# A change to a kernel

A Trainium2 kernel in Tile for eight cores. Each change is traced through the code before it is run; then its result is given, and at the end why.

## The inputs

From the reference program:

~~~python
D_MODEL = 1024
BATCH = 1
SEQ = 1024
DEPTH = 2
HEAD_DIM = 64
N_HEADS_GDN = D_MODEL // 2 // HEAD_DIM
N_HEADS_RWKV = D_MODEL // 2 // HEAD_DIM
W_GDN = N_HEADS_GDN * HEAD_DIM
W_RWKV = N_HEADS_RWKV * HEAD_DIM
CONV_WIDTH = 4
GDN_CHUNK = 64
RWKV_DECAY_LORA = 64
RWKV_ICLR_LORA = 64
RWKV_GATE_LORA = 128
RWKV_GN_EPS = 64e-5
RWKV_IN = 3 * W_RWKV + RWKV_DECAY_LORA + RWKV_ICLR_LORA + RWKV_GATE_LORA
AB_IN = 4 * W_GDN + 2 * N_HEADS_GDN + RWKV_IN
AB_SPLITS = [3 * W_GDN, 4 * W_GDN, 4 * W_GDN + N_HEADS_GDN, 4 * W_GDN + 2 * N_HEADS_GDN]
RWKV_SPLITS = [W_RWKV, 2 * W_RWKV, 3 * W_RWKV, 3 * W_RWKV + RWKV_DECAY_LORA,
               3 * W_RWKV + RWKV_DECAY_LORA + RWKV_ICLR_LORA]
N_HEADS_RET = 8
RET_KEY_DIM = D_MODEL // N_HEADS_RET
RET_VAL_DIM = 2 * RET_KEY_DIM
W_RET_V = N_HEADS_RET * RET_VAL_DIM
RET_IN = 2 * D_MODEL + 2 * W_RET_V
RET_SPLITS = [D_MODEL, 2 * D_MODEL, 2 * D_MODEL + W_RET_V]
RET_CHUNK = 128
RET_GN_EPS = 1e-6
D_FF = 4 * D_MODEL
~~~

The reference program's inputs, by name, type and shape, before any split over the cores:

~~~text
x: bfloat16 [1, 1024, 1024]
norm_mix_pre: bfloat16 [2, 1024]
norm_mix_post: bfloat16 [2, 1024]
norm_mlp_pre: bfloat16 [2, 1024]
norm_mlp_post: bfloat16 [2, 1024]
mlp_w_up: bfloat16 [2, 1024, 4096]
mlp_w_down: bfloat16 [2, 4096, 1024]
ab_w_in: bfloat16 [1, 1024, 3856]
gdn_conv_w: bfloat16 [1, 4, 1536]
gdn_a_log: bfloat16 [1, 8]
gdn_dt_bias: bfloat16 [1, 8]
gdn_norm_w: bfloat16 [1, 64]
rwkv_mu: bfloat16 [1, 1792]
rwkv_w0: bfloat16 [1, 512]
rwkv_w2: bfloat16 [1, 64, 512]
rwkv_a0: bfloat16 [1, 512]
rwkv_a2: bfloat16 [1, 64, 512]
rwkv_g2: bfloat16 [1, 128, 512]
rwkv_k_k: bfloat16 [1, 512]
rwkv_k_a: bfloat16 [1, 512]
rwkv_r_k: bfloat16 [1, 8, 64]
rwkv_ln_w: bfloat16 [1, 512]
rwkv_ln_b: bfloat16 [1, 512]
ab_w_out: bfloat16 [1, 1024, 1024]
ret_w_in: bfloat16 [1, 1024, 6144]
ret_gn_w: bfloat16 [1, 2048]
ret_w_out: bfloat16 [1, 2048, 1024]
~~~

## The kernel

This version passes the check below. Parts that the changes do not touch are left out, as marked.

~~~python
import numpy as np
import ml_dtypes
from concourse import mybir
import concourse.bass as bass
from concourse.kernels.custom_comms import mesh
F32 = mybir.dt.float32
BF = mybir.dt.bfloat16
A = mybir.AluOpType
AF = mybir.ActivationFunctionType
AX = mybir.AxisListType
GROUPS = [list(range(8))]
EM5 = float(np.exp(-0.5))
# ... lines 13 to 25 left out
def _consts():
# ... lines 27 to 30 left out
    ident = np.eye(128)
# ... lines 32 to 50 left out
        perm[2 * j + 1, 2 * j] = -1.0
        perm[2 * j, 2 * j + 1] = 1.0
    bits["perm"] = perm
    bits["caus"] = (i[:, None] <= i[None, :])
    off, o, arrs = {}, 0, []
    for k, v in bits.items():
        v = np.asarray(v, np.float32)
        off[k] = (o, o + v.shape[1])
        o += v.shape[1]
        arrs.append(v)
    cb = np.concatenate(arrs, 1).astype(ml_dtypes.bfloat16)
    sel = np.zeros((8, 8 * 128))
    for n in range(8):
        sel[n, n * 128:(n + 1) * 128] = 1.0
# ... lines 65 to 75 stand in the diff
    th = (np.arange(1024, dtype=np.float32)[None, :] * ang[:, None]).astype(np.float64)
    cs = np.repeat(np.cos(th), 2, 0)
    sn = np.repeat(np.sin(th), 2, 0)
    rope = np.concatenate([cs, sn], 1)
    lg = np.log1p(-np.exp2(-5.0 - np.arange(8)))
# ... lines 81 to 87 stand in the diff
    V, S, G, PE = nc.vector, nc.scalar, nc.gpsimd, nc.tensor
    cn, off = _consts()
    cd = {k: nc.inline_tensor(v, name="cst_" + k) for k, v in cn.items()}
    rope_d, gam_d = cd["rope"], cd["gam"]
    pid = nc.sync.partition_id()
    out_d = outs[0]
    strict, last = [False], {}
    def hold(fn):
        def call(*args, **kw):
            i = fn(*args, **kw)
            if strict[0]:
                e = i.ins.engine
                if e in last:
                    order(i, last[e])
                last[e] = i
            return i
        return call
    TT, TS, STT, CP, RED, CPR = [hold(f) for f in (V.tensor_tensor, V.tensor_scalar, V.scalar_tensor_tensor, V.tensor_copy, V.tensor_reduce, V.copy_predicated)]
    MM, TR = hold(PE.matmul), hold(PE.transpose)
    SC, SACT, STAB = hold(S.copy), hold(S.activation), hold(S.preload_act_table_set)
    GT, GTS, GCP = hold(G.tensor_tensor), hold(G.tensor_scalar), hold(G.tensor_copy)
    DMA = nc.sync.dma_start
    def after(dma, inst):
        tc.add_manual_dep(dma.ins, inst.ins.name, mybir.DependencyInfo(mybir.DependencyClass.Sync, mybir.DependencyReason.DATA), reason="keep the queue free")
    NOSYNC = mybir.DependencyInfo(mybir.DependencyClass.NoSync, mybir.DependencyReason.DATA)
    def order(a, b):
        tc.add_manual_dep(a.ins, b.ins.name, NOSYNC, reason="issue order")
    tab_now, tab_users = [], []
    def ACT(out, in_, func, **kw):
        i = SACT(out, in_, func, **kw)
        if func in (AF.Ln, AF.Exp, AF.Silu, AF.Tanh):
            if tab_now:
                tc.add_manual_dep(i.ins, tab_now[-1].ins.name, NOSYNC, reason="table set")
            tab_users.append(i)
        return i
    def table(name):
        p = STAB(name)
        for u in tab_users:
            tc.add_manual_dep(p.ins, u.ins.name, NOSYNC, reason="table set")
        tab_users.clear()
        tab_now.append(p)
    LNEXP, SILU = "natural_log_exp_and_others", "silu_and_others"
    from contextlib import ExitStack
    with ExitStack() as es:
        CP_ = es.enter_context(tc.sbuf_pool(name="cst", bufs=1))
        RG = es.enter_context(tc.sbuf_pool(name="ring", bufs=6))
        psx = ExitStack()
        psp = [psx.enter_context(tc.psum_pool(name="ps0", bufs=2))]
        def ps32(tag="pa"):
            return psp[0].tile([128, 512], F32, tag=tag, name="L%d_" % __import__("sys")._getframe(1).f_lineno)
        def ps16(tag="pa"):
            return psp[0].tile([128, 1024], BF, tag=tag, name="L%d_" % __import__("sys")._getframe(1).f_lineno)
        cb = CP_.tile([128, cn["cb"].shape[1]], BF, name="cb")
        identt = CP_.tile([128, 128], BF, name="identt")
        ident = identt[:]
        def C(k):
            return cb[:, off[k][0]:off[k][1]]
        mh = CP_.tile([128, 16], F32, name="mh")
        G.memset(mh[:], -0.5)
        eps6 = CP_.tile([128, 1], F32, name="eps6")
# ... lines 148 to 157 left out
        def ring(src, gate=None):
# ... lines 159 to 174 left out
        def rstd(P, ss, np_=128, n=1, scale=1.0 / 1024, eps=None, name="rst"):
# ... lines 176 to 185 left out
        def fl(t):
            return t.rearrange("p a b -> p (a b)")
# ... lines 188 to 192 left out
        def post(P, f, wpost, scl):
            ss = P.tile([128, 2], F32, name="jss")
            tmp = P.tile([128, 1024], F32, name="jtmp")
            for i in range(2):
                sq = P.tile([128, 512], BF, name="jsq", tag="jsc", bufs=2)
# ... lines 198 to 210 left out
        def junction(P, f, wpost, hin, scl, wpre):
# ... lines 212 to 230 left out
            sq = P.tile([128, 1024], BF, name="jsq2")
# ... lines 232 to 261 left out
            return f
        with tc.sbuf_pool(name="m0", bufs=1) as P:
            esG = ExitStack()
            PG = esG.enter_context(tc.sbuf_pool(name="m0g", bufs=1))
            PB = esG.enter_context(tc.sbuf_pool(name="m0b", bufs=1))
            esA = ExitStack()
            PA = esA.enter_context(tc.sbuf_pool(name="m0a", bufs=1))
            PEr = esA.enter_context(tc.sbuf_pool(name="m0e", bufs=1))
            rA = RG.tile([128, 2, 8, 4, 128], BF, tag="ring", name="rgA")
            rB = RG.tile([128, 8192], BF, tag="ring", name="rgB")
            rC = RG.tile([128, 8192], BF, tag="ring", name="rgC")
            uTh0 = [rA[:, i] for i in range(2)]
            cols = {}
            def carve(t, n):
# ... lines 276 to 285 stand in the diff
            g2 = carve(rC, 512)
            wr = ins["ab_w_in"][0].rearrange("(k p) c -> p k c", p=128)
            xf = ins["x"][0]
            nc.scalar.dma_start(out=ident, in_=cd["id"][:, :])
            nrow = carve(rC, 128)[0:32]
            nc.scalar.dma_start(out=nrow[0:16], in_=ins["norm_mix_pre"].rearrange("l (k p) -> (l k) p", p=128))
            nc.scalar.dma_start(out=nrow[16:32], in_=ins["norm_mlp_pre"].rearrange("l (k p) -> (l k) p", p=128))
            mu = PA.tile([128, 4], BF, name="mu")
            mud = ins["rwkv_mu"].rearrange("o c -> c o")
            with nc.allow_non_contiguous_dma("small columns"):
                nc.scalar.dma_start(out=mu[:, 2:4], in_=ins["rwkv_mu"][0, 1536:1792].rearrange("(a p) -> p a", p=128))
            x8 = carve(rC, 1024)[0:8]
            oh = PA.tile([8, 1], BF, name="oh")
            DMA(out=xown[:], in_=xf[bass.ds(pid * 128, 128), :])
            DMA(out=x8, in_=xf.rearrange("(n t) d -> n t d", t=128)[:, 127, :])
            with nc.allow_non_contiguous_dma("one column"):
                DMA(out=oh[:], in_=cd["prev"][bass.ds(pid, 1), :, :].rearrange("o a b -> (o a) b"))
# ... lines 303 to 314 stand in the diff
            rows = P.tile([128, 6, 64], BF, name="rows")
            colc = P.tile([128, 5], F32, name="colc")
            sel = P.tile([128, 8 * 128], BF, name="sel")
            G.memset(sel[:], 0.0)
            late_loads = []
            def wload(T, j, o):
                return DMA(out=win[T][:, :, j * 64:(j + 1) * 64], in_=wr[:, :, bass.ds(pid * 64 + o, 64)])
            DMA(out=winl, in_=wr[:, :, 3600:3856])
            DMA(out=w2p[0:64, 0, :], in_=ins["rwkv_w2"][0])
            DMA(out=w2p[64:128, 1, :], in_=ins["rwkv_a2"][0])
# ... lines 325 to 356 stand in the diff
            for nm in ("norm_mix_post", "norm_mlp_post"):
                wn[nm, 0] = bcrow(CP_, ins[nm][0], 1024, "%s%d" % (nm, 0), nc.sync)
            def rb(i, n=8):
                return rows[:, i, :].unsqueeze(1).to_broadcast([128, n, 64])
            def cb3(ap, n=8):
                return ap.unsqueeze(2).to_broadcast([128, n, 64])
            wcol = CP_.tile([128, 4, 8], BF, name="wcol")
            p = ps16("pb")
            PE.transpose(p[:, 0:32], nrow, ident[0:32, 0:32])
            CP(wcol[:].rearrange("p a b -> p (a b)"), p[:, 0:32])
            def norm_rows(x, np_, nm):
                sqd = PA.tile([128, 1024], BF, name="sqd")
                ss = PA.tile([128, 2], F32, name="xss", bufs=2)
                ACT(sqd[0:np_, 0:512], x[:, 0:512], AF.Square, accum_out=ss[0:np_, 0:1])
                STT(out=sqd[0:np_, 512:1024], in0=x[:, 512:1024], scalar=1.0, in1=x[:, 512:1024], op0=A.mult, op1=A.mult, accum_out=ss[0:np_, 1:2])
# ... lines 372 to 379 left out
            def proj_mm(T, pp, kh_, h):
                m = MT_[T]
                for k in range(4 * kh_, 4 * kh_ + 4):
                    i = MM(pp[h][0:m, :], lhsT=win[T][:, k, :], rhs=uTh0[k // 4][:, 4 * h:4 * h + 4, k % 4, :], start=(k == 0), stop=(k == 7))
                return i
            def proj_cp(T, pp):
                m = MT_[T]
                for h in range(2):
                    (CP if h == 0 else SC)(pc[T][0:m, 3 + 512 * h:515 + 512 * h], pp[h][0:m, :])
# ... lines 389 to 397 left out
            exchange([(uTh0[i].rearrange("p r k t -> p r (k t)"), uo[:, 4 * i:4 * i + 4].rearrange("p k t -> p (k t)")) for i in range(2)], repeat="R p f -> S p R f")
            u8 = norm_rows(x8, 8, 8)
            table(SILU)
            strict[0] = True
            uown = PA.tile([128, 8, 129], BF, name="uown", tag="xu", bufs=2)
            p = ps32("pb")
            for k in range(8):
                MM(p[:, k:k + 1], lhsT=u8[0:8, k * 128:(k + 1) * 128], rhs=oh[:], start=True, stop=True)
            uin = CP(uown[:, :, 1:129], uo[:])
            TT(out=uown[:, :, 0:1], in0=p[:, 0:8].unsqueeze(2), in1=wcol[:, 0, :].unsqueeze(2), op=A.mult)
            for d in late_loads:
                after(d, uin)
            p = ps32("pb")
            for j in range(2):
                for k in range(8):
# ... lines 413 to 420 stand in the diff
                STT(out=xs[:, j], in0=xs[:, j], scalar=mu[:, 2 + j:3 + j], in1=rp[:, j, 1:129], op0=A.mult, op1=A.add)
            lin = PA.tile([128, 128], BF, name="lin")
# ... lines 423 to 428 stand in the diff
            for j in range(2):
                p = ps32("pb")
                MM(p[:], lhsT=ones1[:], rhs=wa0[0:1, j, :], start=True, stop=False)
                MM(p[:], lhsT=lin[:], rhs=w2p[:, j, :], start=False, stop=True)
                dst = thf[:] if j == 0 else ls[:, :, 128:192]
                ACT(dst, p[:].rearrange("p (a b) -> p a b", b=64), AF.Tanh, scale=0.5)
            CP(ls[:, :, 0:64], thf[:])
            TT(out=ls[:, :, 64:128], in0=thf[:], in1=ls[:, :, 0:64], op=A.subtract)
# ... lines 437 to 450 stand in the diff
            gmB = PB.tile([128, 8, 128], BF, name="gmB")
            for t in (Xr, gmA, gmB):
                G.memset(t[:], 0.0)
            kv = P.tile([128, 8, 128], BF, name="kv")
# ... lines 455 to 461 stand in the diff
                    n = b * 4 + i
# ... lines 463 to 478 stand in the diff
            gate_inst = GTS(out=an[:], in0=ta, scalar1=-0.5, scalar2=-0.5, op0=A.mult, op1=A.add)
            am = PEr.tile([128, 8, 64], BF, name="am")
            GTS(out=am[:], in0=ta, scalar1=0.5, scalar2=-0.5, op0=A.mult, op1=A.add)
# ... lines 482 to 516 stand in the diff
            rt = PB.tile([128, 8, 64], BF, name="rt")
            kt = PEr.tile([128, 8, 64], BF, name="kt", tag="kkr")
            bt = PEr.tile([128, 8, 64], BF, name="bt", tag="sqr")
            kh = PB.tile([128, 8, 64], BF, name="kh")
# ... lines 521 to 585 stand in the diff
                Xd = PI.tile([128, 8, 128], BF, name="Xd", tag="Xd" + nm)
                for b in range(2):
                    TT(out=Xd[:, b * 4:b * 4 + 4], in0=Xall(b), in1=C("blk").unsqueeze(1).to_broadcast([128, 4, 128]), op=A.mult)
                cur = None
                for s in LVL:
                    p = ps32(tag)
                    for n in range(8):
                        MM(p[:, n * 32:n * 32 + 32], lhsT=Xd[:, n, :], rhs=id32 if cur is None else cur[:, n, :], start=True, stop=True)
                    Z = PI.tile([128, 8, 32], BF, name="Z", tag="Zi" + nm, bufs=2)
                    TT(out=Z[:], in0=p[:, 0:256].rearrange("p (a b) -> p a b", b=32), in1=C("lv%d" % s).unsqueeze(1).to_broadcast([128, 8, 32]), op=A.mult)
                    new = PI.tile([128, 8, 32], BF, name="Ui", tag="Ui" + nm, bufs=2)
                    if cur is None:
                        TT(out=new[:], in0=Z[:], in1=id32.unsqueeze(1).to_broadcast([128, 8, 32]), op=A.add)
# ... lines 599 to 607 left out
                    T = PI.tile([128, 8, 32], BF, name="Ti", tag="Ti" + nm, bufs=2)
# ... lines 609 to 615 left out
                for r in (slice(0, 32), slice(32, 64)):
                    G.tensor_copy(T64[r, :, r], T[r])
                p = ps32(tag)
                for n in range(8):
                    for r1 in (0, 64):
                        a, b = slice(r1, r1 + 32), slice(r1 + 32, r1 + 64)
                        MM(p[a, n * 32:n * 32 + 32], lhsT=X(n)[b, a], rhs=cur[b, n, :], start=True, stop=True, tile_position=(r1 + 32, r1))
                V1 = PI.tile([128, 8, 32], BF, name="V1", tag="Zi" + nm, bufs=2)
                for r1, cp in ((64, CP), (0, S.copy)):
                    cp(fl(V1[r1:r1 + 32]), p[r1:r1 + 32, 0:256])
                p = ps32(tag)
                for n in range(8):
                    for r1 in (0, 64):
                        a = slice(r1, r1 + 32)
                        MM(p[a, n * 32:n * 32 + 32], lhsT=T[a, n, :], rhs=V1[a, n, :], start=True, stop=True, tile_position=(r1, r1))
                    MM(p[32:64, 256 + n * 32:256 + n * 32 + 32], lhsT=V1[0:32, n, :], rhs=T[0:32, n, :], start=True, stop=True, tile_position=(0, 32))
# ... lines 632 to 638 stand in the diff
                for b, cp in ((0, CP), (1, S.copy)):
                    cp(fl(V2[:, b * 4:b * 4 + 4]), p[0:64, b * 256:b * 256 + 256])
                p = ps32(tag)
                for n in range(8):
                    o = slice(n * 64, n * 64 + 64)
                    MM(p[0:64, o], lhsT=T64[:, n, :], rhs=V2[:, n, :], start=True, stop=True)
# ... lines 645 to 723 stand in the diff
            to_cm(2, kt, CP)
            to_cm(1, rt, S.copy)
            for b in range(4):
                p = ps32("pb")
                for i in range(2):
                    n = b * 2 + i
                    MM(p[:, i * 256:(i + 1) * 256], lhsT=rcm[:, n, 2, :], rhs=fl(rcm[:, n, 0:2, :]), start=True, stop=True)
                V.copy_predicated(out=gmA[:, b * 2:b * 2 + 2].rearrange("p a b c -> p a (b c)"), mask=C("mrw").bitcast(u16)[:, 0:256].unsqueeze(1).to_broadcast([128, 2, 256]),
                                  data=p[:].rearrange("p (a b) -> p a b", b=256))
            p = ps32("pb")
            for n in range(8):
                MM(p[:, n * 64:(n + 1) * 64], lhsT=gmA[:, n, 0, :], rhs=vr[:, n, :], start=True, stop=True)
            S.copy(Rr[:, :, 64:128], p[:].rearrange("p (a b) -> p a b", b=64))
            for b in range(2):
                p = ps32("pb")
# ... lines 739 to 743 left out
            GT(out=kh[:], in0=kp[:], in1=e_ha[:], op=A.mult)
            GT(out=bh[:], in0=bn[:], in1=e_ha[:], op=A.mult)
            dgr = PB.tile([64, 8, 64], F32, name="dgr")
            GT(out=dgr[:], in0=identf.unsqueeze(1).to_broadcast([64, 8, 64]), in1=Dr[:].unsqueeze(2).to_broadcast([64, 8, 64]), op=A.mult)
            Rg = PB.tile([128, 8, 128], BF, name="Rg")
            qe = PB.tile([128, 8, 64], BF, name="qe")
            kd = PB.tile([128, 8, 64], BF, name="kd")
            gz = PB.tile([128, 8, 64], BF, name="gz")
            sb8 = PB.tile([128, 8], F32, name="sb8")
            TT(out=sb8[:], in0=es_[:, 0:8], in1=nbeta[:], op=A.mult)
            GT(out=Rg[:, :, 0:64], in0=kv[:, :, 0:64], in1=cb3(sb8[:]), op=A.mult)
            GT(out=Rg[:, :, 64:128], in0=kv[:, :, 64:128], in1=cb3(beta[:]), op=A.mult)
            GT(out=kd[:], in0=kv[:, :, 0:64], in1=cb3(es_[:, 8:16]), op=A.mult)
            dgg = PB.tile([64, 8, 64], F32, name="dgg")
            GT(out=dgg[:], in0=identf.unsqueeze(1).to_broadcast([64, 8, 64]), in1=bd[:].unsqueeze(2).to_broadcast([64, 8, 64]), op=A.mult)
# ... lines 759 to 775 stand in the diff
                    MM(p[:, i * 128:(i + 1) * 128], lhsT=gcm[:, 0, n, :], rhs=gcm[:, 1, n, :], start=True, stop=True)
                TT(out=fl(atT[:, b * 4:b * 4 + 4]), in0=p[:], in1=fl(Eu[:, b * 4:b * 4 + 4]), op=A.mult)
            GT(out=qe[:], in0=qz[:, :, 0:64], in1=cb3(es_[:, 16:24]), op=A.mult)
            GT(out=gz[:], in0=qz[:, :, 64:128], in1=rb(4), op=A.mult)
            rk1 = PEr.tile([128, 8, 64], BF, name="rk1", tag="sqr")
            GT(out=rk1[:], in0=r_, in1=kp[:], op=A.mult)
            GT(out=rk1[:], in0=rk1[:], in1=rb(5), op=A.mult)
            bon = PB.tile([128, 8], F32, name="bon")
            V.tensor_reduce(out=bon[:], in_=rk1[:], axis=AX.X, op=A.add)
            lwg = PB.tile([128, 8, 64], BF, name="lwg")
            tg = PB.tile([128, 8, 64], BF, name="tg")
            GT(out=lwg[:], in0=gate, in1=rb(2), op=A.mult)
            GT(out=tg[:], in0=vr[:], in1=cb3(bon[:]), op=A.mult)
            GT(out=tg[:], in0=tg[:], in1=rb(3), op=A.add)
# ... lines 790 to 1061 left out
~~~

## The check

Each version is built for the chip and then run in the instruction-level simulator with its race detector on. The run must end, and the outputs must be finite and agree with the reference within bounds. A version can fail by a data race, a semaphore race, a deadlock, NaN or inf, wrong values, a read of memory that it has not written, or a refusal by the build. The simulator fills memory that was never written with NaN and refuses most reads of bytes that still belong to an earlier tile. Tile gives a tile its slot at its first write; tiles of one tag take their slots in the order in which the code first writes them, while other ready work may be reordered; a deadlock over slots is found when the kernel is built.

## Change 1, to the kernel above

~~~diff
--- before.py
+++ after.py
@@ -65,11 +65,8 @@
     t = i
     colc = np.stack([-0.5 * EM5 * (t + 1), -0.5 * EM5 * t, 0.5 * EM5 * (t + 1),
                      -0.5 * EM5 * (127 - t), np.full(128, -0.5 * EM5 * 128)], 1).astype(np.float32)
-    bsel = np.zeros((8, 16, 2))
     prev = np.zeros((8, 8, 1))
     for p in range(8):
-        bsel[p, p, 0] = 1.0
-        bsel[p, 8 + p, 1] = 1.0
         if p:
             prev[p, p - 1, 0] = 1.0
     ang = (1.0 / (10000.0 ** np.linspace(0.0, 1.0, 64))).astype(np.float32)
@@ -81,7 +78,7 @@
     tt = np.arange(1024) + 1
     gam = np.concatenate([np.exp(lg[:, None] * tt), np.exp(-lg[:, None] * tt) * 128 ** -0.5], 1)
     bf = ml_dtypes.bfloat16
-    return dict(id=ident.astype(bf), cb=cb, sel=sel.astype(bf), colc=colc, bsel=bsel.astype(bf), prev=prev.astype(bf),
+    return dict(id=ident.astype(bf), cb=cb, sel=sel.astype(bf), colc=colc, prev=prev.astype(bf),
                 rope=rope.astype(bf), gam=gam.astype(bf)), off
 def kernel(tc, ins, outs):
     nc = tc.nc
@@ -276,10 +273,12 @@
                 o = cols.get(id(t), 0)
                 cols[id(t)] = o + n
                 return t[:, o:o + n]
-            MT_ = [128, 128, 128, 80]
+            MT_ = [128, 128, 128, 64]
             win = [carve(rB, 8 * m).rearrange("p (k m) -> p k m", m=m) for m in MT_]
             winl = carve(rB, 2048).rearrange("p (k m) -> p k m", m=256)
-            ls = carve(rB, 2048).rearrange("p (k m) -> p k m", m=256)
+            lsf = carve(rB, 2080)
+            ls = lsf.rearrange("p (k m) -> p k m", m=260)
+            wba = carve(rB, 128).rearrange("p (k m) -> p k m", m=16)
             pc = [carve(rC, 1028) for _ in range(4)]
             w2p = carve(rC, 1024).rearrange("p (a b) -> p a b", b=512)
             wa0 = carve(rC, 1024).rearrange("p (a b) -> p a b", b=512)
@@ -303,12 +302,11 @@
             ones1 = PA.tile([1, 128], BF, name="ones1")
             G.memset(ones1[:], 1.0)
             cw = PA.tile([128, 2, 4], BF, name="cw")
-            dg3 = PA.tile([128, 2, 66], BF, name="dg3")
+            dg3 = PA.tile([64, 2, 64], BF, name="dg3")
             dgc = PA.tile([128, 2, 4, 128], BF, name="dgc")
             dg2 = PA.tile([128, 2, 128], BF, name="dg2")
             G.memset(cw[:], 0.0)
             G.memset(cw[64:128, 1, 3:4], 1.0)
-            G.memset(dg3[:], 0.0)
             G.memset(w2p[64:128, 0, :], 0.0)
             G.memset(w2p[0:64, 1, :], 0.0)
             ab = P.tile([128, 2], BF, name="ab")
@@ -325,32 +323,31 @@
             DMA(out=wa0[0:1, 0, :], in_=ins["rwkv_w0"][:, :])
             DMA(out=wa0[0:1, 1, :], in_=ins["rwkv_a0"][:, :])
             DMA(out=g2, in_=ins["rwkv_g2"][0])
-            wload(2, 0, 2064)
-            wload(2, 1, 2576)
             LL = late_loads.append
+            DMA(out=wba, in_=wr[:, :, 2048:2064])
             with nc.allow_non_contiguous_dma("small columns"):
+                cwd = ins["gdn_conv_w"][0].rearrange("j c -> c j")
+                DMA(out=cw[0:64, 0, :], in_=cwd[bass.ds(pid * 64 + 512, 64), :])
+                DMA(out=cw[64:128, 0, :], in_=cwd[bass.ds(pid * 64 + 1024, 64), :])
+                DMA(out=cw[0:64, 1, :], in_=cwd[bass.ds(pid * 64, 64), :])
+                wload(0, 0, 512)
+                wload(0, 1, 1024)
                 DMA(out=mu[0:64, 0:1], in_=mud[bass.ds(pid * 64, 64), :])
                 DMA(out=mu[64:128, 0:1], in_=mud[bass.ds(pid * 64 + 512, 64), :])
-                LL(wload(3, 0, 3088))
-                LL(DMA(out=win[3][:, :, 64:80], in_=wr[:, :, 2048:2064]))
+                LL(wload(2, 0, 2064))
+                LL(wload(2, 1, 2576))
                 LL(DMA(out=cb[:], in_=cd["cb"][:, :]))
-                LL(DMA(out=mu[0:64, 1:2], in_=mud[bass.ds(pid * 64 + 1024, 64), :]))
-                LL(DMA(out=dg3[64:80, 1, 64:66], in_=cd["bsel"][bass.ds(pid, 1), :, :].rearrange("o a b -> (o a) b")))
+                LL(DMA(out=colc[:], in_=cd["colc"][:, :]))
                 LL(DMA(out=rows[:, 1, :], in_=ins["rwkv_k_a"][0].partition_broadcast(128)))
                 LL(DMA(out=rows[:, 0, :], in_=ins["rwkv_k_k"][0].partition_broadcast(128)))
-                LL(DMA(out=colc[:], in_=cd["colc"][:, :]))
-                LL(wload(0, 0, 512))
-                LL(wload(0, 1, 1024))
                 LL(DMA(out=ab[:, 0:1], in_=ins["gdn_a_log"][0].partition_broadcast(128)))
                 LL(DMA(out=ab[:, 1:2], in_=ins["gdn_dt_bias"][0].partition_broadcast(128)))
-                cwd = ins["gdn_conv_w"][0].rearrange("j c -> c j")
-                LL(DMA(out=cw[0:64, 0, :], in_=cwd[bass.ds(pid * 64 + 512, 64), :]))
-                LL(DMA(out=cw[64:128, 0, :], in_=cwd[bass.ds(pid * 64 + 1024, 64), :]))
-                LL(DMA(out=cw[0:64, 1, :], in_=cwd[bass.ds(pid * 64, 64), :]))
+                LL(DMA(out=sel[0:8], in_=cd["sel"][:, :]))
+                LL(DMA(out=sel[32:40], in_=cd["sel"][:, :]))
+                LL(DMA(out=mu[0:64, 1:2], in_=mud[bass.ds(pid * 64 + 1024, 64), :]))
+                LL(wload(3, 0, 3088))
             LL(wload(1, 0, 0))
             LL(wload(1, 1, 1536))
-            LL(DMA(out=sel[0:8], in_=cd["sel"][:, :]))
-            LL(DMA(out=sel[32:40], in_=cd["sel"][:, :]))
             for i, nm in ((2, "rwkv_ln_w"), (3, "rwkv_ln_b"), (4, "gdn_norm_w")):
                 LL(DMA(out=rows[:, i, :], in_=ins[nm][0].partition_broadcast(128)))
             LL(DMA(out=rows[:, 5, :], in_=ins["rwkv_r_k"][0, 0].partition_broadcast(128)))
@@ -413,8 +410,11 @@
                     MM(p[:, j * 256:j * 256 + 129], lhsT=winl[:, k, j * 128:(j + 1) * 128], rhs=uown[:, k, :], start=(k == 0), stop=(k == 7))
             rp = PA.tile([128, 2, 129], F32, name="rp", tag="xu", bufs=2)
             CP(rp[:], p[:].rearrange("p (a b) -> p a b", b=256)[:, :, 0:129])
-            pp2 = [ps32("pa"), ps32("pa")]
-            proj_mm(2, pp2, 0, 0)
+            pp0 = [ps32("pa"), ps32("pa")]
+            q = ps32("pb")
+            for k in range(8):
+                MM(q[:, 0:16], lhsT=uown[:, k, 1:129], rhs=wba[:, k, :], start=(k == 0), stop=(k == 7))
+            proj_mm(0, pp0, 0, 0)
             xs = PA.tile([128, 2, 128], F32, name="xs", tag="xu", bufs=2)
             TT(out=xs[:], in0=rp[:, :, 0:128], in1=rp[:, :, 1:129], op=A.subtract)
             for j in range(2):
@@ -423,6 +423,7 @@
             gin = PA.tile([128, 128], BF, name="gin")
             ACT(lin[0:64], xs[0:64, 0], AF.Tanh)
             CP(lin[64:128], xs[64:128, 0])
+            CP(lsf.bitcast(F32).rearrange("p (k m) -> p k m", m=130)[:, :, 128:130], q[:, 0:16].rearrange("p (a b) -> p b a", a=2))
             ACT(gin[:], xs[:, 1], AF.Tanh, scale=0.5)
             TS(out=gin[:], in0=gin[:], scalar1=0.5, scalar2=0.5, op0=A.mult, op1=A.add)
             thf = PA.tile([128, 8, 64], F32, name="thf", tag="sqd")
@@ -437,14 +438,15 @@
             p = ps32("pb")
             MM(p[:], lhsT=gin[:], rhs=g2, start=True, stop=True)
             SC(ls[:, :, 192:256], p[:].rearrange("p (a b) -> p a b", b=64))
-            table(LNEXP)
-            lr = P.tile([128, 8, 256], BF, name="lr")
+            for T in range(2):
+                GT(out=dgc[:, T], in0=ident.unsqueeze(1).to_broadcast([128, 4, 128]), in1=cw[:, T, :].unsqueeze(2).to_broadcast([128, 4, 128]), op=A.mult)
+            lr = P.tile([128, 8, 260], BF, name="lr")
             mesh.tile_mesh_alltoall_device(tc, lr[:], ls, replica_groups=GROUPS)
-            proj_mm(2, pp2, 0, 1)
+            proj_mm(0, pp0, 0, 1)
             TT(out=dg2[:, 0], in0=ident, in1=mu[:, 0:1].to_broadcast([128, 128]), op=A.mult)
             TT(out=dg2[:, 1], in0=ident, in1=dg2[:, 0], op=A.subtract)
-            proj_mm(2, pp2, 1, 0)
-            proj_mm(2, pp2, 1, 1)
+            proj_mm(0, pp0, 1, 0)
+            proj_mm(0, pp0, 1, 1)
             cf = PG.tile([128, 448], F32, name="cf")
             Xr = PB.tile([128, 8, 128], BF, name="Xr", tag="Xr")
             gmA = PB.tile([128, 8, 2, 128], BF, name="gmA")
@@ -455,7 +457,7 @@
             qz = P.tile([128, 8, 128], BF, name="qz")
             rkr = P.tile([128, 8, 128], BF, name="rkr")
             vr = P.tile([128, 8, 64], BF, name="vr")
-            ba = P.tile([128, 8, 2], F32, name="ba")
+            ba = lr[:].rearrange("p a b -> p (a b)").bitcast(F32).rearrange("p (k m) -> p k m", m=130)[:, :, 128:130]
             def conv(T, dst, b):
                 p = ps32("pa")
                 for i in range(4):
@@ -463,16 +465,10 @@
                     for j in range(4):
                         MM(p[:, i * 128:(i + 1) * 128], lhsT=pc[T][:, n * 128 + j:n * 128 + j + 128], rhs=dgc[:, T, j, :], start=(j == 0), stop=(j == 3))
                 ACT(fl(dst[:, b * 4:b * 4 + 4]), p[:], AF.Silu)
-            proj_cp(2, pp2)
-            pp3 = [ps32("pa"), ps32("pa")]
-            proj_mm(3, pp3, 0, 0)
-            for b in range(2):
-                p = ps32("pb")
-                for i in range(4):
-                    n = b * 4 + i
-                    for j in range(2):
-                        MM(p[:, i * 128:(i + 1) * 128], lhsT=pc[2][:, n * 128 + 2 + j:n * 128 + 130 + j], rhs=dg2[:, j, :], start=(j == 0), stop=(j == 1))
-                (SC if b == 0 else CP)(fl(rkr[:, b * 4:b * 4 + 4]), p[:])
+            proj_cp(0, pp0)
+            pp2 = [ps32("pa"), ps32("pa")]
+            proj_mm(2, pp2, 0, 0)
+            proj_mm(2, pp2, 0, 1)
             ta = lr[:, :, 128:192]
             gate = lr[:, :, 192:256]
             an = PEr.tile([128, 8, 64], BF, name="an")
@@ -482,35 +478,116 @@
             GT(out=am[:], in0=am[:], in1=rb(1), op=A.mult)
             GCP(cf[:, 0:320], cb[:, 0:320])
             GCP(cf[:, 320:448], ident)
-            for T in range(2):
-                GT(out=dgc[:, T], in0=ident.unsqueeze(1).to_broadcast([128, 4, 128]), in1=cw[:, T, :].unsqueeze(2).to_broadcast([128, 4, 128]), op=A.mult)
             pxs = []
-            for nm in ("tri_e", "tri_i", "tri_r"):
-                q = ps32("pi" if nm != "tri_r" else "pj")
+            def cum(nm, tag):
+                q = ps32(tag)
                 pxs.append(q)
                 MM(q[:], lhsT=C(nm), rhs=lr[:, :, 0:64], start=True, stop=False)
                 MM(q[:], lhsT=C(nm), rhs=lr[:, :, 64:128], start=False, stop=True)
-            px, pi, pr = pxs
-            pd = ps32("pj")
-            for n in range(8):
-                MM(pd[0:64, n:n + 1], lhsT=lr[:, n, 0:64], rhs=C("ones")[:, 0:1], start=True, stop=False)
-                MM(pd[0:64, n:n + 1], lhsT=lr[:, n, 64:128], rhs=C("ones")[:, 0:1], start=False, stop=True)
-            proj_mm(3, pp3, 0, 1)
+            cum("tri_e", "pi")
+            cum("tri_i", "pi")
+            proj_mm(2, pp2, 1, 0)
+            proj_mm(2, pp2, 1, 1)
+            proj_cp(2, pp2)
+            for b in range(2):
+                conv(0, kv, b)
+            table(LNEXP)
+            beta = PG.tile([128, 8], F32, name="beta")
+            TS(out=beta[:], in0=ba[:, :, 0], scalar1=-1.0, scalar2=80.0, op0=A.mult, op1=A.min)
+            xa_ = PG.tile([128, 8], F32, name="xa_")
+            TT(out=xa_[:], in0=ba[:, :, 1], in1=ab[:, 1:2].to_broadcast([128, 8]), op=A.add)
+            nab = PG.tile([128, 8], F32, name="nab")
+            STT(out=nab[:], in0=xa_[:], scalar=-1.0, in1=xa_[:], op0=A.mult, op1=A.min)
+            ea = PG.tile([128, 1], F32, name="ea")
+            sp = PG.tile([128, 8], F32, name="sp")
+            gg = PG.tile([128, 8], F32, name="gg")
+            nbeta = PG.tile([128, 8], F32, name="nbeta")
+            ACT(sp[:], nab[:], AF.Exp)
+            ACT(ea[:], ab[:, 0:1], AF.Exp)
+            ACT(sp[:], sp[:], AF.Ln, bias=1.0)
+            ACT(beta[:], beta[:], AF.Exp)
+            for b in range(2):
+                p = ps32("pb")
+                for i in range(4):
+                    n = b * 4 + i
+                    for j in range(2):
+                        MM(p[:, i * 128:(i + 1) * 128], lhsT=pc[2][:, n * 128 + 2 + j:n * 128 + 130 + j], rhs=dg2[:, j, :], start=(j == 0), stop=(j == 1))
+                (SC if b == 0 else CP)(fl(rkr[:, b * 4:b * 4 + 4]), p[:])
+            STT(out=gg[:], in0=xa_[:], scalar=0.0, in1=sp[:], op0=A.max, op1=A.add)
+            TS(out=gg[:], in0=gg[:], scalar1=ea[:], scalar2=-1.0, op0=A.mult, op1=A.mult)
             e_in = PEr.tile([128, 8, 64], BF, name="e_in")
             e_ex = PEr.tile([128, 8, 64], BF, name="e_ex")
             e_mi = PEr.tile([128, 8, 64], BF, name="e_mi")
             e_ha = PEr.tile([128, 8, 64], BF, name="e_ha")
-            ACT(fl(e_ex[:]), px[:], AF.Exp, scale=-0.5 * EM5, bias=colc[:, 1:2])
-            ACT(fl(e_mi[:]), pi[:], AF.Exp, scale=0.5 * EM5, bias=colc[:, 2:3])
+            px, pi = pxs
             r_ = rkr[:, :, 0:64]
             kr = rkr[:, :, 64:128]
             kkr = PEr.tile([128, 8, 64], BF, name="kkr")
+            sq = PEr.tile([128, 8, 64], BF, name="sqr")
+            ssr = PB.tile([128, 8], F32, name="ssr")
+            gcm = PG.tile([64, 2, 8, 128], BF, name="gcm")
+            ssg = PG.tile([128, 16], F32, name="ssg")
+            lnr = PG.tile([128, 16], F32, name="lnr")
+            rAB = PG.tile([128, 16], F32, name="rAB")
+            es_ = PG.tile([128, 24], F32, name="es_")
+            sx = PG.tile([128, 16], F32, name="sx")
+            nrA = PG.tile([128, 8], F32, name="nrA")
+            gcs = PG.tile([128, 16], F32, name="gcs")
+            bd = PG.tile([64, 8], F32, name="bd")
+            sqg = [PG.tile([128, 8, 64], BF, name="sqg%d" % j, tag=("V2g", "sqg1")[j]) for j in range(2)]
+            def key_sq(j, src):
+                o = slice(8 * j, 8 * j + 8)
+                TT(out=sqg[j][:], in0=src[:, :, 0:64], in1=src[:, :, 0:64], op=A.mult)
+                RED(out=ssg[:, o], in_=sqg[j][:], axis=AX.X, op=A.add)
+            def key_cm(j, src, cp):
+                p = ps16("pa")
+                for n in range(8):
+                    TR(p[0:64, n * 128:(n + 1) * 128], src[:, n, 0:64], ident)
+                cp(fl(gcm[:, j]), p[0:64, :])
+            def decay_rows(j):
+                o = slice(8 * j, 8 * j + 8)
+                pgt = ps32("pa")
+                TR(pgt[0:8, 0:128], rAB[:, o], cf[:, 320:448])
+                MM(pgt[32:40, 0:128], lhsT=rAB[:, o], rhs=cf[:, 320:448], start=True, stop=True, tile_position=(0, 32))
+                ghl = PG.tile([40, 128], BF, name="ghl", tag="ghl%d" % j)
+                G.memset(ghl[:], 0.0)
+                CP(ghl[0:8, :], pgt[0:8, 0:128])
+                TT(out=ghl[32:40, :], in0=pgt[32:40, 0:128], in1=ghl[0:8, :], op=A.subtract)
+                return ghl
+            def decay(b, nm, dst, ghl, scale, bias):
+                p = ps32("pa")
+                MM(p[:], lhsT=ident, rhs=C(nm).unsqueeze(1).to_broadcast([128, 4, 128]), start=True, stop=False, skip_group_check=True)
+                for i in range(4):
+                    so_ = (b * 4 + i) * 128
+                    MM(p[:, i * 128:(i + 1) * 128], lhsT=sel[0:40, so_:so_ + 128], rhs=ghl[:], start=False, stop=True, skip_group_check=True)
+                for i in range(4):
+                    n = b * 4 + i
+                    ACT(dst[:, n, :], p[:, i * 128:(i + 1) * 128], AF.Exp, scale=scale, bias=bias[:, n:n + 1])
+            ACT(fl(e_ex[:]), px[:], AF.Exp, scale=-0.5 * EM5, bias=colc[:, 1:2])
+            key_sq(0, kv)
+            pg = ps32("pi")
+            MM(pg[:, 0:8], lhsT=cf[:, 0:128], rhs=gg[:], start=True, stop=True)
+            MM(pg[:, 8:16], lhsT=cf[:, 128:256], rhs=gg[:], start=True, stop=True)
+            MM(pg[0:64, 16:24], lhsT=cf[:, 256:320], rhs=gg[:], start=True, stop=True)
+            ACT(lnr[:, 0:8], ssg[:, 0:8], AF.Ln, bias=eps6[:])
+            CP(gcs[:], pg[:, 0:16])
+            STT(out=rAB[:, 0:8], in0=lnr[:, 0:8], scalar=0.5, in1=gcs[:, 0:8], op0=A.mult, op1=A.add)
+            STT(out=sx[:, 0:8], in0=lnr[:, 0:8], scalar=-0.5, in1=gcs[:, 0:8], op0=A.mult, op1=A.add)
             TT(out=kkr[:], in0=kr, in1=rb(0), op=A.mult)
-            sq = PEr.tile([128, 8, 64], BF, name="sqr")
+            ghl0 = decay_rows(0)
             TT(out=sq[:], in0=kkr[:], in1=kkr[:], op=A.mult)
-            ssr = PB.tile([128, 8], F32, name="ssr")
             RED(out=ssr[:], in_=sq[:], axis=AX.X, op=A.add)
+            key_cm(0, kv, SC)
             rr = rstd(PB, ssr[:], 128, 8, 1.0)
+            ACT(fl(e_mi[:]), pi[:], AF.Exp, scale=0.5 * EM5, bias=colc[:, 2:3])
+            cum("tri_r", "pj")
+            pr = pxs[2]
+            El = PG.tile([128, 8, 128], BF, name="El", tag="Zg")
+            Eu = PG.tile([128, 8, 128], BF, name="Eu", tag="Tg")
+            Xg = PG.tile([128, 8, 128], BF, name="Xg")
+            atT = PG.tile([128, 8, 128], BF, name="atT")
+            for b in range(2):
+                decay(b, "negl", El, ghl0, -1.0, sx)
             kk = PEr.tile([128, 8, 64], BF, name="kk")
             bn = an
             Rr = PB.tile([128, 8, 128], BF, name="Rr")
@@ -521,65 +598,47 @@
             bh = PB.tile([128, 8, 64], BF, name="bh")
             rcm = PEr.tile([64, 8, 4, 128], BF, name="rcm")
             kp = am
-            TT(out=dg3[0:64, 0, 0:64], in0=ident[0:64, 0:64], in1=mu[0:64, 1:2].to_broadcast([64, 64]), op=A.mult)
-            TT(out=dg3[0:64, 1, 0:64], in0=ident[0:64, 0:64], in1=dg3[0:64, 0, 0:64], op=A.subtract)
             TT(out=kk[:], in0=kkr[:], in1=cb3(rr[:]), op=A.mult)
             TT(out=Rr[:, :, 0:64], in0=kk[:], in1=e_ex[:], op=A.mult)
             TT(out=bn[:], in0=an[:], in1=kk[:], op=A.mult)
             TT(out=bt[:], in0=bn[:], in1=e_mi[:], op=A.mult)
-            ACT(fl(e_in[:]), pi[:], AF.Exp, scale=-0.5 * EM5, bias=colc[:, 0:1])
-            ACT(fl(e_ha[:]), pr[:], AF.Exp, scale=-0.5 * EM5, bias=colc[:, 3:4])
-            Dr = PB.tile([64, 8], F32, name="Dr")
-            ACT(Dr[:], pd[0:64, 0:8], AF.Exp, scale=-0.5 * EM5, bias=colc[0:64, 4:5])
+            TS(out=beta[:], in0=beta[:], scalar1=1.0, scalar2=None, op0=A.add)
+            nbeta_i = hold(V.reciprocal)(out=beta[:], in_=beta[:])
+            TS(out=nbeta[:], in0=beta[:], scalar1=-1.0, scalar2=None, op0=A.mult)
             def to_cm(j, src, cp):
                 p = ps16("pb")
                 for n in range(8):
                     TR(p[0:64, n * 128:(n + 1) * 128], src[:, n, 0:64], ident)
                 cp(rcm[:, :, j, :], p[0:64, :].rearrange("p (a b) -> p a b", b=128))
             u16 = mybir.dt.uint16
-            proj_mm(3, pp3, 1, 0)
             to_cm(0, Rr, CP)
-            to_cm(3, bt, SC)
-            proj_mm(3, pp3, 1, 1)
-            proj_cp(3, pp3)
-            pp0 = [ps32("pa"), ps32("pa")]
-            p0 = proj_mm(0, pp0, 0, 0)
-            for b in range(2):
+            def x_g(b):
+                p = ps32("pa")
+                for i in range(4):
+                    n = b * 4 + i
+                    MM(p[:, i * 128:(i + 1) * 128], lhsT=gcm[:, 0, n, :], rhs=gcm[:, 0, n, :], start=True, stop=True)
+                for i in range(4):
+                    n = b * 4 + i
+                    STT(out=Xg[:, n, :], in0=p[:, i * 128:(i + 1) * 128], scalar=nbeta[:, n:n + 1], in1=El[:, n, :], op0=A.mult, op1=A.mult)
+            def x_r(b):
                 p = ps32("pb")
                 for i in range(4):
                     n = b * 4 + i
                     MM(p[:, i * 128:(i + 1) * 128], lhsT=rcm[:, n, 0, :], rhs=rcm[:, n, 3, :], start=True, stop=True)
                 CPR(out=Xr[:, b * 4:b * 4 + 4], mask=C("mrw").bitcast(u16)[:, 384:512].unsqueeze(1).to_broadcast([128, 4, 128]),
                     data=p[:].rearrange("p (a b) -> p a b", b=128))
+            x_g(0)
+            to_cm(3, bt, SC)
+            x_g(1)
+            x_r(0)
+            x_r(1)
             strict[0] = False
-            for b in range(2):
-                p = ps32("pi")
-                for i in range(4):
-                    n = b * 4 + i
-                    for j in range(2):
-                        MM(p[:, i * 128:i * 128 + 66], lhsT=pc[3][0:80, n * 128 + 2 + j:n * 128 + 130 + j], rhs=dg3[0:80, j, :], start=(j == 0), stop=(j == 1))
-                pv = p[:].rearrange("p (a b) -> p a b", b=128)
-                CP(ba[:, b * 4:b * 4 + 4], pv[:, :, 64:66])
-                SC(vr[:, b * 4:b * 4 + 4], pv[:, :, 0:64])
-            beta = PG.tile([128, 8], F32, name="beta")
-            TS(out=beta[:], in0=ba[:, :, 0], scalar1=-1.0, scalar2=80.0, op0=A.mult, op1=A.min)
-            ACT(beta[:], beta[:], AF.Exp)
-            TS(out=beta[:], in0=beta[:], scalar1=1.0, scalar2=None, op0=A.add)
-            V.reciprocal(out=beta[:], in_=beta[:])
-            nbeta = PG.tile([128, 8], F32, name="nbeta")
-            TS(out=nbeta[:], in0=beta[:], scalar1=-1.0, scalar2=None, op0=A.mult)
-            xa_ = PG.tile([128, 8], F32, name="xa_")
-            TT(out=xa_[:], in0=ba[:, :, 1], in1=ab[:, 1:2].to_broadcast([128, 8]), op=A.add)
-            nab = PG.tile([128, 8], F32, name="nab")
-            STT(out=nab[:], in0=xa_[:], scalar=-1.0, in1=xa_[:], op0=A.mult, op1=A.min)
-            ea = PG.tile([128, 1], F32, name="ea")
-            ACT(ea[:], ab[:, 0:1], AF.Exp)
-            sp = PG.tile([128, 8], F32, name="sp")
-            ACT(sp[:], nab[:], AF.Exp)
-            ACT(sp[:], sp[:], AF.Ln, bias=1.0)
-            gg = PG.tile([128, 8], F32, name="gg")
-            STT(out=gg[:], in0=xa_[:], scalar=0.0, in1=sp[:], op0=A.max, op1=A.add)
-            TS(out=gg[:], in0=gg[:], scalar1=ea[:], scalar2=-1.0, op0=A.mult, op1=A.mult)
+            ACT(bd[:], pg[0:64, 16:24], AF.Exp)
+            STT(out=sx[:, 8:16], in0=lnr[:, 0:8], scalar=-0.5, in1=gcs[:, 8:16], op0=A.mult, op1=A.add)
+            TS(out=nrA[:], in0=rAB[:, 0:8], scalar1=-1.0, scalar2=None, op0=A.mult)
+            ACT(es_[:, 0:16], sx[:], AF.Exp)
+            TT(out=dg3[:, 0], in0=ident[0:64, 0:64], in1=mu[0:64, 1:2].to_broadcast([64, 64]), op=A.mult)
+            TT(out=dg3[:, 1], in0=ident[0:64, 0:64], in1=dg3[:, 0], op=A.subtract)
             identf = cf[0:64, 320:384]
             id32 = C("id32")
             def inverse(nm, PI, X, Xall, tag):
@@ -632,7 +691,7 @@
                 for r1, cp in ((64, CP), (0, S.copy)):
                     cp(U[r1:r1 + 32, :, r1 + 32:r1 + 64], p[r1:r1 + 32, 0:256].rearrange("p (a b) -> p a b", b=32))
                 CP(T64[32:64, :, 0:32], p[32:64, 256:512].rearrange("p (a b) -> p a b", b=32))
-                V2 = PI.tile([64, 8, 64], BF, name="V2", tag="sqq" if nm == "g" else "V2r")
+                V2 = PI.tile([64, 8, 64], BF, name="V2", tag="V2" + nm)
                 p = ps32(tag)
                 for n in range(8):
                     MM(p[0:64, n * 64:n * 64 + 64], lhsT=X(n)[64:128, 0:64], rhs=U[64:128, n, 64:128], start=True, stop=True)
@@ -645,79 +704,27 @@
                 for b, cp in ((0, CP), (1, S.copy)):
                     cp(U[0:64, b * 4:b * 4 + 4, 64:128], p[0:64, b * 256:b * 256 + 256].rearrange("p (a b) -> p a b", b=64))
                 return U
+            Ug = inverse("g", PG, lambda n: Xg[:, n, :], lambda b: Xg[:, b * 4:b * 4 + 4], "pi")
             Ur = inverse("r", PB, lambda n: Xr[:, n, :], lambda b: Xr[:, b * 4:b * 4 + 4], "pj")
-            table(SILU)
-            for kh_, h in ((0, 1), (1, 0), (1, 1)):
-                p0 = proj_mm(0, pp0, kh_, h)
-            proj_cp(0, pp0)
+            ACT(fl(e_in[:]), pi[:], AF.Exp, scale=-0.5 * EM5, bias=colc[:, 0:1])
+            ACT(fl(e_ha[:]), pr[:], AF.Exp, scale=-0.5 * EM5, bias=colc[:, 3:4])
+            pd = ps32("pb")
+            for n in range(8):
+                MM(pd[0:64, n:n + 1], lhsT=lr[:, n, 0:64], rhs=C("ones")[:, 0:1], start=True, stop=False)
+                MM(pd[0:64, n:n + 1], lhsT=lr[:, n, 64:128], rhs=C("ones")[:, 0:1], start=False, stop=True)
+            Dr = PB.tile([64, 8], F32, name="Dr")
+            ACT(Dr[:], pd[0:64, 0:8], AF.Exp, scale=-0.5 * EM5, bias=colc[0:64, 4:5])
+            pp3 = [ps32("pa"), ps32("pa")]
+            for kh_, h in ((0, 0), (0, 1), (1, 0), (1, 1)):
+                proj_mm(3, pp3, kh_, h)
+            proj_cp(3, pp3)
             for b in range(2):
-                conv(0, kv, b)
-            table(LNEXP)
-            pg = ps32("pa")
-            MM(pg[:, 0:8], lhsT=cf[:, 0:128], rhs=gg[:], start=True, stop=True)
-            MM(pg[:, 8:16], lhsT=cf[:, 128:256], rhs=gg[:], start=True, stop=True)
-            MM(pg[0:64, 16:24], lhsT=cf[:, 256:320], rhs=gg[:], start=True, stop=True)
-            gcs = PG.tile([128, 16], F32, name="gcs")
-            CP(gcs[:], pg[:, 0:16])
-            bd = PG.tile([64, 8], F32, name="bd")
-            ACT(bd[:], pg[0:64, 16:24], AF.Exp)
-            gcm = PG.tile([64, 2, 8, 128], BF, name="gcm")
-            ssg = PG.tile([128, 16], F32, name="ssg")
-            lnr = PG.tile([128, 16], F32, name="lnr")
-            rAB = PG.tile([128, 16], F32, name="rAB")
-            es_ = PG.tile([128, 24], F32, name="es_")
-            sx = PG.tile([128, 16], F32, name="sx")
-            def key_norm(j, src):
-                o = slice(8 * j, 8 * j + 8)
-                sq = PG.tile([128, 8, 64], BF, name="sqg", tag="sqq")
-                TT(out=sq[:], in0=src[:, :, 0:64], in1=src[:, :, 0:64], op=A.mult)
-                V.tensor_reduce(out=ssg[:, o], in_=sq[:], axis=AX.X, op=A.add)
-                ACT(lnr[:, o], ssg[:, o], AF.Ln, bias=eps6[:])
-                p = ps16("pa")
-                for n in range(8):
-                    PE.transpose(p[0:64, n * 128:(n + 1) * 128], src[:, n, 0:64], ident)
-                (CP if j == 0 else S.copy)(fl(gcm[:, j]), p[0:64, :])
-            def decay_rows(j):
-                o = slice(8 * j, 8 * j + 8)
-                pgt = ps32("pa")
-                PE.transpose(pgt[0:8, 0:128], rAB[:, o], cf[:, 320:448])
-                MM(pgt[32:40, 0:128], lhsT=rAB[:, o], rhs=cf[:, 320:448], start=True, stop=True, tile_position=(0, 32))
-                ghl = PG.tile([40, 128], BF, name="ghl", bufs=2)
-                G.memset(ghl[:], 0.0)
-                CP(ghl[0:8, :], pgt[0:8, 0:128])
-                TT(out=ghl[32:40, :], in0=pgt[32:40, 0:128], in1=ghl[0:8, :], op=A.subtract)
-                return ghl
-            def decay(nm, dst, ghl, scale, bias):
-                for b in range(2):
-                    p = ps32("pa")
-                    MM(p[:], lhsT=ident, rhs=C(nm).unsqueeze(1).to_broadcast([128, 4, 128]), start=True, stop=False, skip_group_check=True)
-                    for i in range(4):
-                        so_ = (b * 4 + i) * 128
-                        MM(p[:, i * 128:(i + 1) * 128], lhsT=sel[0:40, so_:so_ + 128], rhs=ghl[:], start=False, stop=True, skip_group_check=True)
-                    for i in range(4):
-                        n = b * 4 + i
-                        ACT(dst[:, n, :], p[:, i * 128:(i + 1) * 128], AF.Exp, scale=scale, bias=bias[:, n:n + 1])
-            key_norm(0, kv)
-            STT(out=rAB[:, 0:8], in0=lnr[:, 0:8], scalar=0.5, in1=gcs[:, 0:8], op0=A.mult, op1=A.add)
-            STT(out=sx[:, 0:8], in0=lnr[:, 0:8], scalar=-0.5, in1=gcs[:, 0:8], op0=A.mult, op1=A.add)
-            STT(out=sx[:, 8:16], in0=lnr[:, 0:8], scalar=-0.5, in1=gcs[:, 8:16], op0=A.mult, op1=A.add)
-            El = PG.tile([128, 8, 128], BF, name="El", tag="Zg")
-            Eu = PG.tile([128, 8, 128], BF, name="Eu", tag="Tg")
-            Xg = PG.tile([128, 8, 128], BF, name="Xg")
-            atT = PG.tile([128, 8, 128], BF, name="atT")
-            decay("negl", El, decay_rows(0), -1.0, sx)
-            for b in range(2):
-                p = ps32("pa")
+                p = ps32("pb")
                 for i in range(4):
                     n = b * 4 + i
-                    MM(p[:, i * 128:(i + 1) * 128], lhsT=gcm[:, 0, n, :], rhs=gcm[:, 0, n, :], start=True, stop=True)
-                for i in range(4):
-                    n = b * 4 + i
-                    STT(out=Xg[:, n, :], in0=p[:, i * 128:(i + 1) * 128], scalar=nbeta[:, n:n + 1], in1=El[:, n, :], op0=A.mult, op1=A.mult)
-            nrA = PG.tile([128, 8], F32, name="nrA")
-            TS(out=nrA[:], in0=rAB[:, 0:8], scalar1=-1.0, scalar2=None, op0=A.mult)
-            ACT(es_[:, 0:16], sx[:], AF.Exp)
-            Ug = inverse("g", PG, lambda n: Xg[:, n, :], lambda b: Xg[:, b * 4:b * 4 + 4], "pi")
+                    for j in range(2):
+                        MM(p[:, i * 64:i * 64 + 64], lhsT=pc[3][0:64, n * 128 + 2 + j:n * 128 + 130 + j], rhs=dg3[:, j, :], start=(j == 0), stop=(j == 1))
+                SC(vr[:, b * 4:b * 4 + 4], p[:, 0:256].rearrange("p (a b) -> p a b", b=64))
             STT(out=kp[:], in0=am[:], scalar=1.0, in1=kr, op0=A.add, op1=A.mult)
             TT(out=kt[:], in0=kp[:], in1=e_mi[:], op=A.mult)
             TT(out=rt[:], in0=r_, in1=e_in[:], op=A.mult)
@@ -759,17 +766,20 @@
             table(SILU)
             pp1 = [ps32("pa"), ps32("pa")]
             for kh_, h in ((0, 0), (0, 1), (1, 0), (1, 1)):
-                order(proj_mm(1, pp1, kh_, h), p0)
+                proj_mm(1, pp1, kh_, h)
             proj_cp(1, pp1)
             for b in range(2):
                 conv(1, qz, b)
             table(LNEXP)
-            key_norm(1, qz)
+            key_sq(1, qz)
+            ACT(lnr[:, 8:16], ssg[:, 8:16], AF.Ln, bias=eps6[:])
+            key_cm(1, qz, SC)
             TS(out=lnr[:, 8:16], in0=lnr[:, 8:16], scalar1=-0.5, scalar2=-float(np.log(8.0)), op0=A.mult, op1=A.add)
             TT(out=rAB[:, 8:16], in0=gcs[:, 0:8], in1=lnr[:, 8:16], op=A.add)
             ACT(es_[:, 16:24], rAB[:, 8:16], AF.Exp)
-            decay("negu", Eu, decay_rows(1), 1.0, nrA)
+            ghl1 = decay_rows(1)
             for b in range(2):
+                decay(b, "negu", Eu, ghl1, 1.0, nrA)
                 p = ps32("pa")
                 for i in range(4):
                     n = b * 4 + i
~~~

### Trace

1. Hunks in order.
   - Constants: `bsel` goes from `_consts` and its return.
   - Carves: `MT_[3]` 80→64; `ls` becomes `[128, 8, 260]` on `lsf`; new `wba`, all in `rB`.
   - `dg3` becomes `[64, 2, 64]`, memset gone.
   - Loads: `wba`, `cw` and `win[0]` early; `win[2]` late; others reordered.
   - Projection: new `q` on tag `pb`; `pp0` replaces `pp2` first on `pa`.
   - New `CP` of `q` into `lsf` as fp32.
   - `dgc` earlier; `table(LNEXP)` removed there; `lr` 260 wide.
   - `ba` becomes an fp32 view of `lr`.
   - GDN front half moves inside the strict region: `kv`, `beta`, `gg`, `pg` on `pi`, `ghl0`, `El`, `Xg`; `tri_r` alone on `pj`.
   - `V2` tag becomes `"V2" + nm`; `sqg[0]` shares `V2g`, `sqg[1]` gets `sqg1`.
   - After the inverses: `e_in`, `e_ha`, `pd` (`pb`), `pp3`, `vr`.
   - Tail: `order(..., p0)` removed; `decay` takes `b`.

2. Space in `rB`. The `win` carves take 3·1024 + 512 = 3584 elements, `winl` ends at 5632, `lsf` at 7712, `wba` at 7840, below 8192. `rC` carves are unchanged. SBUF growth is 64 bytes for `lr` and about 1 KiB for `sqg1`, with `ba` gone; the total cannot be formed from the printed lines.

3. Alignment of the fp32 view. `lsf` starts at byte 11264 within `rB`. A row of `ls` is 520 bytes; fp32 elements 128:130 of 130 are bf16 elements 256:260, byte 512 of the row. All are multiples of 4, which meets the Trainium skill's rule on SBUF operand starts (SBUF page). `bitcast` gives 1040 fp32 = 8·130, so the rearrange divides evenly.

4. Is every byte of `ls` written before the exchange? 0:64 by `CP(ls[:, :, 0:64], thf[:])`, 64:128 by the subtract, 128:192 by the tanh, 192:256 by `SC`, 256:260 by the new `CP`. No gap; NaN cannot travel this way.

5. Do the values of `ba` match? `wba` holds columns 2048:2064, eight of each kind. `q[:, 0:16].rearrange("p (a b) -> p b a", a=2)` puts column k and 8+k into row k of `ls`. Row k goes to core k, so core p receives columns p and 8+p for token block r in `lr[:, r]`. The deleted `bsel[p, p, 0]` and `bsel[p, 8 + p, 1]` chose the same columns at the current token (`j = 1`). `uown[:, k, 1:129]` is the unshifted copy of `uo`, the source of the exchanged `uTh0`. Same quantity, in fp32 now. Whether the mesh all-to-all accepts a 520-byte row lies outside the printed lines.

6. Tag `xu` has two buffers: can `xs` overwrite `uown` while `q` reads it? The release of `uown` depends on all its accessors, including the eight `q` matmuls. Those are traced before `xs` and need `wba`, `uown`, a `pb` slot and the PE work ahead of them. They never wait on `xs`, so no cycle.

7. Tag `pb` around `q`. The previous-row tile is freed by `TT(out=uown[:, :, 0:1]...)`, so `q` takes that slot. For j = 0 the next `p` takes the slot freed by `CP(rp[:]...)`; for j = 1 it needs `q` freed by `CP(lsf...)`, which stands earlier in the strict VectorE order. It closes.

8. Tag `pa` under the strict order. `pp0` holds both slots until `proj_cp(0)`; only `pb` is taken between. `pp2` takes both, and `proj_cp(2)` frees them before `conv(0, kv, b)`. On the PE, `tri_e` and `tri_i` sit inside the `pp2` stream on `pi`, waiting only for `lr` and `cb`. Late loads wait for `uin`, which needs only `uo` and `uown`. No cycle.

9. Does `conv(0)` find its weights? `cw` is loaded early, its fourth quarter memset, and `dgc` is built by `GT` before the all-to-all. `Silu` runs under `table(SILU)`, still current because the early `table(LNEXP)` was removed; the new `table(LNEXP)` precedes the first `Exp`. The ScalarE page's wrong-set hazard is avoided. The later SILU/LNEXP pair still brackets `conv(1)`.

10. Scalar chain. `TS(beta)`, `xa_`, `nab` on VectorE, then `Exp(sp)`, `Exp(ea)`, `Ln(sp)`, `Exp(beta)`, then `gg`. `ACT(beta)` precedes `TS(... +1)`, reciprocal and `nbeta`, and `nbeta` precedes the first `x_g`. Each read follows its write.

11. Tag `pi`, two slots: `px` in slot 0, `pi` in slot 1. `pg` needs `px` freed, and `ACT(e_ex)` stands before `pg` in the code and waits for nothing later. The suspicion is `pi`: its last reader, `ACT(fl(e_in[:]), pi[:], ...)`, is traced after both inverses, and `inverse("g", ..., "pi")` wants that tag. Can it deadlock? `pg` frees slot 0 through `CP(gcs)` and `ACT(bd)`. For slot 1, `e_in` needs only `pi`, `colc` and the LNEXP load; strict is False by then, so it is not ordered behind the inverse and can be scheduled as ready work. Even an inverse step wanting two slots gets the second. Likewise `pr` on `pj` waits for `e_ha`, independent of the r inverse. No cycle.

12. Strict region, second half. `pa`: `pgt`, `key_cm(0)`, two `decay` tiles, `x_g(0)`, `x_g(1)`; each is read by VectorE or ScalarE work that precedes its second successor. `pb`: `to_cm(0)`, `to_cm(3)`, `x_r(0)`, `x_r(1)`. VectorE order is `CP` of `to_cm(0)`, `STT` of `x_g(0)`, `STT` of `x_g(1)`, `CPR`. ScalarE order is `e_mi`, `El`, then `SC` of `to_cm(3)`. PE order matches. The last wait, `x_r(1)` on `to_cm(3)`'s slot, meets a ScalarE copy already queued before it.

13. SBUF tags. `V2g`: `sqg[0]` is written and reduced before `inverse("g")` writes `V2`; `sqg[1]` no longer shares it. `sqr`: `sq`, `bt`, `rk1` keep their order. `El` is written and read before the g inverse, `Eu` written after it, as their first writes decide the slots. Any other tiles tagged `Zg` or `Tg` stand in omitted lines; the relative order is the old one.

14. Reads of partial tiles. `sx[:, 8:16]` is written before `ACT(es_[:, 0:16], sx[:])`. `ghl` is memset over 40 rows and `sel` over 128 before its loads. `dg3` is written whole by two `TT`s without its memset; `mu[0:64, 1:2]` is loaded. `pc[3][0:64]` matches `MT_[3] = 64`, with K = 64 on both matmul operands.

15. `vr`: for j = 0 and 1 the offsets 2 and 3 with weights `mu` and `1 - mu` are the former mixture; four 64-column groups run one after another in one bank, so each `first_mm` finds earlier groups complete, which the PSUM page permits. `pd` keeps its start/stop pairs and is read before `Dr` is used.

16. Operand legality. `q` is read by VectorE, not GpSimd; `STT` in `x_g` has one PSUM input; the `wba` load has a contiguous last dimension of 16, outside the non-contiguous guard. `px, pi = pxs` unpacks two entries before `tri_r` adds a third. `p0` has no remaining printed use.

17. No fault is met. The riskiest new access is the fp32 pair carried through the bf16 exchange and read back by `ba`, closed by the `CP(lsf.bitcast(F32)...)` before the all-to-all and the `m=130` view after it. The late `e_in` is second, closed by strict being off and its independence from the inverse. What remains is unseen: the all-to-all's row-size rules and the SBUF total. A pass is forecast.

Verdict before the run: it passes the check (chance of passing: 82 in 100).

### Result

The version produced NaN or inf.

~~~text
concourse.bass_interp.WorkerFailure: Worker process crashed during simulation: 1 (exit code 1), 2 (exit code 1), 4 (exit code 1), 6 (exit code 1), 7 (exit code 1), 8 (exit code 1)
Worker 1 raised bass_rust.NonfiniteError: rgB_130 has 1 nan elements, 0.0030048076923076925%
(The other workers' errors are in this exception's `raised`, and on stderr.)
~~~

## Trying a fix

One element of 0.0030048076923% means 33280 elements, which is 128·260: one destination's row block of `ls`, read as bf16 from ring tile `rgB`. Step 4 shows that every byte is written, so these are not unwritten bytes. `CP(lsf.bitcast(F32)...)` puts two fp32 numbers per row into columns 256:260. Read as bf16, each low half is arbitrary mantissa bits, and about one pattern in 256 has an all-ones exponent and a nonzero fraction. A block holds 128·2 = 256 low halves, so about one NaN is expected. One repair is to send genuine bf16 numbers. Splitting `q` into a rounded part and a remainder, as `thf` already is, keeps the 260 columns and nearly fp32 precision. The fp32 view `ba` of `lr` must go too.

~~~diff
--- before.py
+++ after.py
@@ -424,5 +424,7 @@
             ACT(lin[0:64], xs[0:64, 0], AF.Tanh)
             CP(lin[64:128], xs[64:128, 0])
-            CP(lsf.bitcast(F32).rearrange("p (k m) -> p k m", m=130)[:, :, 128:130], q[:, 0:16].rearrange("p (a b) -> p b a", a=2))
+            qv = q[:, 0:16].rearrange("p (a b) -> p b a", a=2)
+            CP(ls[:, :, 256:258], qv)
+            TT(out=ls[:, :, 258:260], in0=qv, in1=ls[:, :, 256:258], op=A.subtract)
             ACT(gin[:], xs[:, 1], AF.Tanh, scale=0.5)
             TS(out=gin[:], in0=gin[:], scalar1=0.5, scalar2=0.5, op0=A.mult, op1=A.add)
@@ -458,5 +460,4 @@
             rkr = P.tile([128, 8, 128], BF, name="rkr")
             vr = P.tile([128, 8, 64], BF, name="vr")
-            ba = lr[:].rearrange("p a b -> p (a b)").bitcast(F32).rearrange("p (k m) -> p k m", m=130)[:, :, 128:130]
             def conv(T, dst, b):
                 p = ps32("pa")
@@ -494,7 +495,8 @@
             table(LNEXP)
             beta = PG.tile([128, 8], F32, name="beta")
-            TS(out=beta[:], in0=ba[:, :, 0], scalar1=-1.0, scalar2=80.0, op0=A.mult, op1=A.min)
+            STT(out=beta[:], in0=lr[:, :, 256], scalar=-1.0, in1=lr[:, :, 258], op0=A.mult, op1=A.subtract)
+            TS(out=beta[:], in0=beta[:], scalar1=80.0, scalar2=None, op0=A.min)
             xa_ = PG.tile([128, 8], F32, name="xa_")
-            TT(out=xa_[:], in0=ba[:, :, 1], in1=ab[:, 1:2].to_broadcast([128, 8]), op=A.add)
+            STT(out=xa_[:], in0=lr[:, :, 257], scalar=ab[:, 1:2], in1=lr[:, :, 259], op0=A.add, op1=A.add)
             nab = PG.tile([128, 8], F32, name="nab")
             STT(out=nab[:], in0=xa_[:], scalar=-1.0, in1=xa_[:], op0=A.mult, op1=A.min)
~~~

Every element of `ls` becomes a finite bf16 number, and the receiver forms minus the first sum for `beta` and the second sum plus the bias for `xa_`. No tile is added, so the space total stays. The subtract reads `q` before the slot passes on, and only one operand is in PSUM. The remaining risk is a later fault that the stopped run hid, in the long strict region or in the values, or a use of `ba` in left-out lines. Chance of passing: 82 in 100.

The patched version passed the check.

The pass confirms that finite bf16 parts in `ls` clear the NaN, and that no later fault stops this version; it was not run on a chip. It cures the fault and keeps the widened exchange. "Nearly fp32 precision" is too strong: the two parts carry about 16 significant bits against fp32's 24. What is given up is those bits and two more VectorE instructions. The two receiver hunks were not tested alone.

## Why change 1 failed

The rule that decides comes from the message: a bf16 read like this exchange's may hold no NaN, and its elements are judged by the dtype of the access, even though the bytes are only being moved. Before the change the all-to-all of `ls` carried only genuine bf16 numbers, and `ba` was copied from PSUM into its own fp32 tile after that exchange.

On a chip the bytes would arrive intact and `ba` would read the same fp32 values, so only the checker objects (not run).

The trace in hindsight. Step 4 went wrong. It asked whether every byte of `ls` is written, answered "256:260 by the new `CP`", and closed with "NaN cannot travel this way". Written was taken to mean finite.

Step 3 checked only alignment and counts for the same view. Step 5 checked the values as fp32 and never as the bf16 elements that the exchange moves. Step 17 named this pair the riskiest access, but closed it by the matching views at both ends, which prove only that the bits round-trip. Its "No fault is met" and its forecast of a pass are therefore wrong too.

The printed code showed it: `lsf` is carved from `rB`, a BF tile; `lr` is BF; and `mesh.tile_mesh_alltoall_device(tc, lr[:], ls, ...)` takes `ls` without a bitcast. The split of `thf` into `ls[:, :, 0:64]` and `ls[:, :, 64:128]`, the pattern that the patched version follows, stood a few lines below the new `CP`.

Step 12 also shortened the ScalarE order: the `key_cm(0, kv, SC)` copy comes before `e_mi`. No finding depended on it.

To carry over. When a change bitcasts fp32 values into a bf16 buffer that is then copied or exchanged as bf16, check what each 16-bit half reads as: low mantissa halves can be NaN patterns, and this simulator rejects them although the bytes are merely being moved.
